# A change to a kernel

A Trainium2 kernel in Tile. Each change is traced through the code before it is run; then its result is given, and at the end why.

## The inputs

From the reference program:

~~~python
D_MODEL = 1024
BATCH = 1
SEQ = 256
DEPTH = 2
N_MIXERS = 2
N_POOL_GROUPS = 4
POOL_GROUP = D_MODEL // N_POOL_GROUPS
POOL_WINDOWS = (2, 4, 8, 16)
N_HEADS = 16
QK_NOPE = 64
QK_ROPE = 32
V_HEAD = 64
Q_LORA = D_MODEL // 4
KV_LORA = D_MODEL // 8
ROPE_THETA = 10000.0
D_FF = 11 * D_MODEL // 4
Q_BLOCK = 128
EPS = 1e-6
N_MOD = 9
N_POOL_LAYERS = (DEPTH + 1) // 2
N_MLA_LAYERS = DEPTH // 2
ATTN_SCALE = (QK_NOPE + QK_ROPE) ** -0.5
kernel_name = "hybrid_pool_mla_macaron_encoder"
_drawn_inputs = setup_inputs
def setup_inputs(seed: int = 0) -> dict:
    key = jax.random.key(seed)
    ks = jax.random.split(key, 20)
    n = jax.random.normal
    f32 = jnp.float32
    return {
        "x": n(ks[0], (BATCH, SEQ, D_MODEL), f32),
        "c": n(ks[1], (BATCH, D_MODEL), f32),
        "ada_w": n(ks[2], (DEPTH, D_MODEL, N_MOD * D_MODEL), f32) * (0.5 * D_MODEL ** -0.5),
        "ada_b": n(ks[3], (DEPTH, N_MOD * D_MODEL), f32) * 0.01,
        "norm_g": 1.0 + 0.05 * n(ks[4], (DEPTH, 6, D_MODEL), f32),
        "ffn_w_in": n(ks[5], (DEPTH, 2, D_MODEL, 2 * D_FF), f32) * D_MODEL ** -0.5,
        "ffn_w_out": n(ks[6], (DEPTH, 2, D_FF, D_MODEL), f32) * D_FF ** -0.5,
        "pool_w": n(ks[7], (N_POOL_LAYERS, N_POOL_GROUPS, POOL_GROUP, POOL_GROUP), f32) * POOL_GROUP ** -0.5,
        "pool_b": n(ks[8], (N_POOL_LAYERS, N_POOL_GROUPS, POOL_GROUP), f32) * 0.01,
        "pool_scale": 1.0 + 0.05 * n(ks[9], (N_POOL_LAYERS, D_MODEL), f32),
        "mla_w_in": n(ks[10], (N_MLA_LAYERS, D_MODEL, Q_LORA + KV_LORA + QK_ROPE), f32) * D_MODEL ** -0.5,
        "mla_q_norm": 1.0 + 0.05 * n(ks[11], (N_MLA_LAYERS, Q_LORA), f32),
        "mla_kv_norm": 1.0 + 0.05 * n(ks[12], (N_MLA_LAYERS, KV_LORA), f32),
        "mla_w_uq": n(ks[13], (N_MLA_LAYERS, Q_LORA, N_HEADS, QK_NOPE + QK_ROPE), f32) * Q_LORA ** -0.5,
        "mla_w_uk": n(ks[14], (N_MLA_LAYERS, KV_LORA, N_HEADS, QK_NOPE), f32) * KV_LORA ** -0.5,
        "mla_w_uv": n(ks[15], (N_MLA_LAYERS, KV_LORA, N_HEADS, V_HEAD), f32) * KV_LORA ** -0.5,
        "mla_w_o": n(ks[16], (N_MLA_LAYERS, N_HEADS * V_HEAD, D_MODEL), f32) * (N_HEADS * V_HEAD) ** -0.5,
    }
def setup_inputs(seed=0):
    import zlib
    import numpy as np
    out = dict(_drawn_inputs(seed))
    spreads = {}
    factors = {'pool_b': 4.215, 'mla_q_norm': 5.6}
    for name, (base, spread) in spreads.items():
        noise = np.random.default_rng([zlib.crc32(name.encode()), seed]).standard_normal(out[name].shape)
        drawn = base * np.exp(spread * noise) if base else spread * noise
        out[name] = __import__('jax').numpy.asarray(drawn.astype(out[name].dtype))
    for name, factor in factors.items():
        out[name] = (out[name] * factor).astype(out[name].dtype)
    return out
~~~

## The kernel

This version passes the check below. Parts that the changes do not touch are left out, as marked.

~~~python
import math
from contextlib import ExitStack
import numpy as np
import concourse.bass as bass
import concourse.tile as tile
from concourse import mybir
from concourse.masks import make_identity
from concourse._compat import with_exitstack
F32 = mybir.dt.float32
F32R = mybir.dt.float32r
AF = mybir.ActivationFunctionType
ALU = mybir.AluOpType
AX = mybir.AxisListType
P = 128
D = 1024
S = 256
NT = S // P
KD = D // P
DFF = 2816
CW = 256
NCH = DFF // CW
NMOD = 9
EPS = 1e-6
HEADS = 16
NG = 4
GW = D // NG
QL = 256
KVL = 128
WIN_COLS = QL + KVL + 64
N_HL = 12
N_RAW = 4
# ... lines 32 to 56 left out
):
    nc = tc.nc
    PSUM = bass.MemoryType.PSUM
    cpool = ctx.enter_context(tc.tile_pool(name="const", bufs=1))
    hlp = ctx.enter_context(tc.tile_pool(name="hl", bufs=N_HL))
    rawp = ctx.enter_context(tc.tile_pool(name="raw", bufs=N_RAW))
    rowp = ctx.enter_context(tc.tile_pool(name="row", bufs=2))
    smallp = ctx.enter_context(tc.tile_pool(name="small", bufs=2))
    statp = ctx.enter_context(tc.tile_pool(name="stat", bufs=4))
    psum = ctx.enter_context(tc.tile_pool(name="psum", bufs=2, space=PSUM))
    def hl_tile(name, dt=F32R):
        return hlp.tile([P, 2048], dt, tag="hl", name=name)
    def raw_tile(name):
        return rawp.tile([P, 2048], F32, tag="raw", name=name)
    def tr_tile(name):
        return psum.tile([P, 512], F32, tag="tr", name=name)
    def acc_tile(t, name):
        return psum.tile([P, 2, 512], F32, tag=f"acc{t}", name=name, bufs=1)
    def hT_tile(t, part, name):
        return rowp.tile([P, KD, P], F32R, tag=f"hT{part}{t}", name=name, bufs=1)
    def split(h, lo, src):
        nc.scalar.copy(h, src)
        nc.vector.tensor_sub(lo, src, h.bitcast(F32))
    def mm3(ps, lh, ll, rh, rl, first, last):
        nc.tensor.matmul(ps, lhsT=lh, rhs=rh, start=first, stop=False)
        nc.tensor.matmul(ps, lhsT=lh, rhs=rl, start=False, stop=False)
        nc.tensor.matmul(ps, lhsT=ll, rhs=rh, start=False, stop=last)
    c_col = cpool.tile([P, KD], F32, name="c_col")
    nc.sync.dma_start(c_col, c_in.rearrange("o (p k) -> p (o k)", k=KD))
    xt = [rowp.tile([P, D], F32, tag=f"x{t}", name=f"x{t}", bufs=1) for t in range(NT)]
    def load_x(t):
        nc.sync.dma_start(xt[t], x_in[0, t * P : (t + 1) * P, :])
    ident = cpool.tile([P, P], F32, name="ident")
    make_identity(nc, ident)
    ones = cpool.tile([P, P], F32, name="ones")
    nc.vector.memset(ones, 1.0)
    mhalf = cpool.tile([P, 1], F32, name="mhalf")
    nc.vector.memset(mhalf, -0.5)
    sc = cpool.tile([P, KD], F32, name="sc")
    nc.scalar.activation(sc, c_col, AF.Silu)
    cols = cpool.tile([P, 96 + 144 + 3], F32, name="cols")
    C_B = 96
    C_Q = 96 + 144
    C_KV = C_Q + 2
    def load_columns(parts, base):
        rows = smallp.tile([P, P], F32, tag="rows", name="rows", bufs=2)
        n = 0
        for ap in parts:
            r = ap.shape[0]
            nc.sync.dma_start(rows[n : n + r, :], ap)
            n += r
        def turn():
            ps = tr_tile("ps_cols")
            nc.tensor.transpose(ps[:, :n], rows[:n, :], ident[:n, :n])
            nc.vector.tensor_copy(cols[:, base : base + n], ps[:, :n])
        return turn
    turn_g = load_columns([norm_g.rearrange("l m (j p) -> (l m j) p", p=P)], 0)
    turn_b = load_columns([ada_b[0:1, :].rearrange("l (r p) -> (l r) p", p=P)], C_B)
    def load_columns_late():
        return load_columns(
            [
                ada_b[1:2, :].rearrange("l (r p) -> (l r) p", p=P),
                mla_q_norm.rearrange("l (r p) -> (l r) p", p=P),
                mla_kv_norm.rearrange("l (r p) -> (l r) p", p=P),
            ],
            C_B + 72,
        )
    class Bulk:
        def __init__(self):
            self.tasks = []
            self.loaded = 0
            self.highs = 0
            self.done = 0
            self.fin = []
            self.after = []
        def add(self, key, load, high, low, st=None):
            self.tasks.append((key, load, high, low, st))
        def index(self, key):
            return next((i for i, t in enumerate(self.tasks) if t[0] == key), -1)
        def raw(self, key):
            assert self.tasks[self.done][0] == key
            self.advance()
            self.done += 1
            self.highs = max(self.highs, self.done)
            return self.tasks[self.done - 1][4][0]
        def advance(self):
            while self.loaded < len(self.tasks) and self.loaded < self.done + N_RAW:
                self.tasks[self.loaded][1]()
                self.loaded += 1
        def high_to(self, i):
            while self.highs <= i:
                if self.tasks[self.highs][2] is not None:
                    self.tasks[self.highs][2]()
                self.highs += 1
        def step(self):
            self.advance()
            self.high_to(self.done)
            self.tasks[self.done][3]()
            self.done += 1
            self.advance()
        def high(self, key):
            i = self.index(key)
            assert i < self.done + N_RAW
            self.advance()
            self.high_to(i)
        def until(self, key):
            i = self.index(key)
            while self.done <= i:
                self.step()
        def soft(self, n):
            while n > 0 and self.done < len(self.tasks) and self.tasks[self.done][0][0] == "ada":
                self.step()
                n -= 1
        def finish_pe(self):
            self.after += [f() for f in self.fin]
            self.fin = []
        def finish(self):
            self.finish_pe()
            for f in self.after:
                f()
            self.after = []
    bulk = Bulk()
    def split_work(name, st, put, width=2048):
        def high():
            h = hl_tile(f"{name}H")
            nc.scalar.copy(h[:, :width], st[0][:, :width])
            st.append(h)
        def low():
            lo = hl_tile(f"{name}L")
            raw, h = st
            nc.vector.tensor_sub(lo[:, :width], raw[:, :width], h[:, :width].bitcast(F32))
            put(h, lo)
        return high, low
    mods = {}
    held = {}
    def ada_vector(layer, m, finish, hold=None, prefetch=None):
        st = {}
        wv = ada_w[layer].rearrange("(p k) n -> p k n", k=KD)
        def load(q):
            def go():
                if q == 1 and prefetch is not None:
                    prefetch()
                raw = raw_tile(f"ada{layer}{m}{q}")
                nc.sync.dma_start(
                    raw.rearrange("p (k n) -> p k n", k=2), wv[:, 2 * q : 2 * q + 2, m * D : (m + 1) * D]
                )
                st[q] = raw
            return go
        def compute(q):
            def go():
                rv = st.pop(q).rearrange("p (k n) -> p k n", k=2)
                if q == 0:
                    st["acc"] = rowp.tile([P, D], F32, tag="acc", name=f"aacc{layer}{m}")
                acc = st["acc"]
                for j in range(2):
                    ada_step(acc, rv[:, j, :], 2 * q + j)
                if q == 3:
                    if hold is None:
                        bulk.fin.append(lambda: finish(acc))
                    else:
                        held[hold] = lambda: finish(acc)
            return go
        return [(("ada", layer, m, q), load(q), None, compute(q)) for q in range(4)]
    def ada_half(layer, m, hf, accs):
        st = {}
        wv = ada_w[layer].rearrange("(p k) n -> p k n", k=KD)
        c0 = m * D + hf * 512
        def load(q):
            def go():
                raw = raw_tile(f"adah{m}{hf}{q}")
                nc.sync.dma_start(
                    raw.rearrange("p (k n) -> p k n", k=4), wv[:, 4 * q : 4 * q + 4, c0 : c0 + 512]
                )
                st[q] = raw
            return go
        def compute(q):
            def go():
                rv = st.pop(q).rearrange("p (k n) -> p k n", k=4)
                if m not in accs:
                    accs[m] = rowp.tile([P, D], F32, tag="acc", name=f"aacc{layer}{m}")
                acc = accs[m][:, hf * 512 : (hf + 1) * 512]
                for j in range(4):
                    ada_step(acc, rv[:, j, :], 4 * q + j)
                if q == 1:
                    bulk.fin.append(lambda: finish_cols(layer, m, range(hf * 4, hf * 4 + 4))(acc))
            return go
        return [(("adah", m, hf, q), load(q), None, compute(q)) for q in range(2)]
    def ada_step(acc, w, k):
        if k == 0:
            nc.vector.tensor_scalar(acc, w, sc[:, 0:1], None, op0=ALU.mult)
        else:
            nc.vector.scalar_tensor_tensor(acc, w, sc[:, k : k + 1], acc, op0=ALU.mult, op1=ALU.add)
    def finish_cols(layer, m, js=range(KD)):
        def go(acc):
            ps = tr_tile(f"ps_mod{layer}{m}")
            j0, n = js[0], len(js)
            for j in js:
                nc.tensor.matmul(
                    ps[:, j : j + 1],
                    lhsT=acc[:, (j - j0) * P : (j - j0 + 1) * P],
                    rhs=ones[:, 0:1],
                    start=True,
                    stop=True,
                )
            if (layer, m) not in mods:
                mods[layer, m] = cpool.tile([P, KD], F32, name=f"mod{layer}{m}")
            col = mods[layer, m][:, j0 : j0 + n]
            b = C_B + layer * 72 + m * KD + j0
            def after():
                nc.vector.tensor_add(col, ps[:, j0 : j0 + n], cols[:, b : b + n])
                if m % 3 == 1:
                    g = (layer * 6 + 2 * (m // 3)) * KD + j0
                    nc.vector.scalar_tensor_tensor(col, col, 1.0, cols[:, g : g + n], op0=ALU.add, op1=ALU.mult)
            return after
        return go
    def shift_scale(layer, sub):
        return ada_vector(layer, 3 * sub, finish_cols(layer, 3 * sub)) + ada_vector(
            layer, 3 * sub + 1, finish_cols(layer, 3 * sub + 1)
        )
    def gate(layer, sub, hold=None):
        m = 3 * sub + 2
        rows = []
        def prefetch():
            for hf in range(2):
                for ap in (
                    ada_b[layer : layer + 1, m * D + hf * 512 : m * D + (hf + 1) * 512],
                    norm_g[layer, 2 * sub + 1 : 2 * sub + 2, hf * 512 : (hf + 1) * 512],
                ):
                    r = rowp.tile([P, 512], F32, tag="bc", name="bc", bufs=4)
                    nc.sync.dma_start(r, ap.to_broadcast([P, 512]))
                    rows.append(r)
        def finish(acc):
            dst = rowp.tile([P, D], F32, tag="G", name=f"G{layer}{sub}", bufs=1)
            mods[layer, m] = dst
            pss = []
            for hf in range(2):
                ps = tr_tile(f"ps_row{layer}{m}{hf}")
                nc.tensor.matmul(ps, lhsT=ones, rhs=acc[:, hf * 512 : (hf + 1) * 512], start=True, stop=True)
                pss.append(ps)
            def after():
                for hf in range(2):
                    sl = slice(hf * 512, (hf + 1) * 512)
                    nc.vector.tensor_add(dst[:, sl], pss[hf], rows[2 * hf])
                    nc.vector.scalar_tensor_tensor(
                        dst[:, sl], dst[:, sl], 1.0, rows[2 * hf + 1], op0=ALU.add, op1=ALU.mult
                    )
            return after
        return ada_vector(layer, m, finish, hold, prefetch)
    def rstd(ss, k):
        ms = statp.tile([P, 1], F32, tag="ms", name="ms")
        nc.vector.scalar_tensor_tensor(ms, ss[:, 0:1], float(k * EPS), ss[:, 1:2], op0=ALU.add, op1=ALU.add)
        r = statp.tile([P, 1], F32, tag="r", name="r")
        nc.gpsimd.tensor_tensor(r, ms, mhalf, op=ALU.pow)
        return r
    def sumsq_half(ss, src, hf, scale):
        junk = rowp.tile([P, 512], F32, tag="junk", name="junk", bufs=1)
        nc.scalar.activation(
            junk, src[:, hf * 512 : (hf + 1) * 512], AF.Square, scale=scale, accum_out=ss[:, hf : hf + 1]
        )
    def post_norm(t, y, weight):
        ss = statp.tile([P, 2], F32, tag="ss", name="ss")
        for hf in range(2):
            sumsq_half(ss, y, hf, (1.0 / 32.0) / weight)
        return rstd(ss, 1.0 / (weight * weight))
    def post_add(t, y, r, G, last=False):
        tmp = rowp.tile([P, D], F32, tag="xr", name=f"tmp{t}")
        s2 = None if last else statp.tile([P, 2], F32, tag="ss", name="s2")
        for hf in range(2):
            sl = slice(hf * 512, (hf + 1) * 512)
            nc.vector.scalar_tensor_tensor(tmp[:, sl], y[:, sl], r, G[:, sl], op0=ALU.mult, op1=ALU.mult)
            nc.vector.tensor_add(xt[t][:, sl], xt[t][:, sl], tmp[:, sl])
            if last:
                nc.sync.dma_start(out[0, t * P : (t + 1) * P, sl], xt[t][:, sl])
            else:
                sumsq_half(s2, xt[t], hf, 1.0 / 32.0)
        return s2
    def post(t, y, weight, G, last=False):
        return post_add(t, y, post_norm(t, y, weight), G, last)
    def pre_xr(t, s2):
        r = rstd(s2, 1.0)
        xr = rowp.tile([P, D], F32, tag="xr", name=f"xr{t}")
        nc.scalar.activation(xr[:, 0:512], xt[t][:, 0:512], AF.Copy, scale=r)
        nc.vector.tensor_scalar(xr[:, 512:1024], xt[t][:, 512:1024], r, None, op0=ALU.mult)
        return xr
    def pre_half(t, hf, xr, hT, layer, sub, on_act):
        A, B = mods[layer, 3 * sub + 1], mods[layer, 3 * sub]
        hh, hl = hT
        ps = tr_tile(f"ps_h{t}{hf}")
        pv = ps.rearrange("p (j q) -> p j q", j=4)
        for j in range(4):
            kk = hf * 4 + j
            nc.tensor.transpose(pv[:, j, :], xr[:, kk * P : (kk + 1) * P], ident)
        h = rowp.tile([P, 512], F32, tag="hs", name=f"hs{t}{hf}", bufs=4)
        hv = h.rearrange("p (j q) -> p j q", j=4)
        bsl = slice(hf * 4, hf * 4 + 4)
        if on_act:
            for j in range(4):
                kk = hf * 4 + j
                nc.scalar.activation(
                    hv[:, j, :], pv[:, j, :], AF.Identity, bias=B[:, kk : kk + 1], scale=A[:, kk : kk + 1]
                )
        else:
            nc.vector.tensor_mul(hv, pv, A[:, bsl].unsqueeze(2).to_broadcast([P, 4, P]))
            nc.vector.tensor_add(hv, hv, B[:, bsl].unsqueeze(2).to_broadcast([P, 4, P]))
        def high():
            if on_act:
                nc.vector.tensor_copy(hh[:, bsl, :], hv)
            else:
                nc.scalar.copy(hh[:, bsl, :], hv)
        def low():
            nc.vector.tensor_sub(hl[:, bsl, :], hv, hh[:, bsl, :].bitcast(F32))
        return high, low, h
    def new_hT(t):
        return hT_tile(t, "H", f"hTH{t}"), hT_tile(t, "L", f"hTL{t}")
    def pre(t, xr, layer, sub):
        hT = new_hT(t)
        h0, l0, _ = pre_half(t, 0, xr, hT, layer, sub, True)
        h1, l1, _ = pre_half(t, 1, xr, hT, layer, sub, False)
        h0()
        h1()
        l0()
        l1()
        return hT
    def acc2d(a):
        return a.rearrange("p h n -> p (h n)")
    class FFN:
        def __init__(self, layer, fi):
            self.layer, self.fi = layer, fi
            self.wi, self.wo = {}, {}
            self.acc = {}
            self.st = {}
        def task_in(self, c, q):
            wi = ffn_w_in[self.layer, self.fi].rearrange("(k p) (u n) -> p k u n", p=P, u=2)
            st = []
            def load():
                raw = raw_tile(f"wi{c}{q}")
                rv = raw.rearrange("p (k u n) -> p k u n", k=4, u=2)
                for u in range(2):
                    nc.sync.dma_start(rv[:, :, u, :], wi[:, 4 * q : 4 * q + 4, u, c * CW : (c + 1) * CW])
                st.append(raw)
            def put(h, lo):
                self.wi[c, q] = (h.rearrange("p (k n) -> p k n", k=4), lo.rearrange("p (k n) -> p k n", k=4))
            return (("wi", self.layer, self.fi, c, q), load, *split_work(f"wi{c}{q}", st, put), st)
        def task_out(self, c):
            wo = ffn_w_out[self.layer, self.fi].rearrange("(a p) d -> p a d", p=P)
            st = []
            def load():
                raw = raw_tile(f"wo{c}")
                nc.sync.dma_start(raw.rearrange("p (a d) -> p a d", a=2), wo[:, 2 * c : 2 * c + 2, :])
                st.append(raw)
            def put(h, lo):
                self.wo[c] = (h.rearrange("p (a d) -> p a d", a=2), lo.rearrange("p (a d) -> p a d", a=2))
            return (("wo", self.layer, self.fi, c), load, *split_work(f"wo{c}", st, put))
        def plan(self, ada, first_chunk=0):
            ada = list(ada)
            slots = list(range(max(1, first_chunk - 1), NCH - 1))
            per = {c: len(ada) * (i + 1) // len(slots) - len(ada) * i // len(slots) for i, c in enumerate(slots)}
            seq = []
            take = lambda n: [ada.pop(0) for _ in range(min(n, len(ada)))]
            for c in range(first_chunk, NCH):
                if c == 2:
                    seq += [self.task_out(1)]
                seq += [self.task_in(c, 0), self.task_in(c, 1)]
                n = per.get(c - 1, 0)
                seq += take(n // 2)
                if c > 0 and c != 2:
                    seq += [self.task_out(c - 1)]
                seq += take(n - n // 2)
            seq += take(len(ada)) + [self.task_out(NCH - 1)]
            for t in seq:
                bulk.add(*t)
        def need_in(self, c, q):
            bulk.until(("wi", self.layer, self.fi, c, q))
        def high_in(self, c, q):
            bulk.high(("wi", self.layer, self.fi, c, q))
        def high_out(self, c):
            bulk.high(("wo", self.layer, self.fi, c))
        def need_out(self, c):
            bulk.until(("wo", self.layer, self.fi, c))
        def mm_in(self, ps, c, t, hT, ks):
            hh, hl = hT
            for k in ks:
                wh, wl = self.wi[c, k // 4]
                mm3(ps, hh[:, k, :], hl[:, k, :], wh[:, k % 4, :], wl[:, k % 4, :], k == 0, k == KD - 1)
        def act(self, ps, c, t):
            sil = smallp.tile([P, CW], F32, tag="sil", name=f"sil{c}{t}")
            nc.scalar.activation(sil, ps[:, 0:CW], AF.Silu)
            g = smallp.tile([P, CW], F32, tag="g", name=f"g{c}{t}")
            nc.vector.tensor_mul(g, ps[:, CW : 2 * CW], sil)
            self.st[c, t] = g
        def inn(self, c, t, hT):
            ps = psum.tile([P, 512], F32, tag="in", name=f"in{c}{t}")
            self.mm_in(ps, c, t, hT, range(KD))
            return ps
        def tr(self, c, t):
            g = self.st[c, t]
            ps = tr_tile(f"ps_g{c}{t}")
            for a in range(2):
                nc.tensor.transpose(ps[:, a * P : (a + 1) * P], g[:, a * P : (a + 1) * P], ident)
            gh = smallp.tile([P, 2, P], F32R, tag="gH", name=f"gH{c}{t}", bufs=3)
            gl = smallp.tile([P, 2, P], F32R, tag="gL", name=f"gL{c}{t}", bufs=3)
            split(gh, gl, ps[:, 0 : 2 * P].rearrange("p (a q) -> p a q", a=2))
            self.st[c, t] = (gh, gl)
        def outt(self, c, t):
            if t not in self.acc:
                self.acc[t] = acc_tile(t, f"acc{t}")
            acc = self.acc[t]
            gh, gl = self.st.pop((c, t))
            wh, wl = self.wo[c]
            for a in range(2):
                first, last = c == 0 and a == 0, c == NCH - 1 and a == 1
                for lhs, rhs, f, l in ((gh, wh, first, False), (gh, wl, False, False), (gl, wh, False, last)):
                    for hf in range(2):
                        nc.tensor.matmul(
                            acc[:, hf, :],
                            lhsT=lhs[:, a, :],
                            rhs=rhs[:, a, hf * 512 : (hf + 1) * 512],
                            start=f,
                            stop=l,
                        )
        def head(self, hT0, chain1):
            c1 = chain1()
            self.need_in(0, 1)
            ps = self.inn(0, 0, hT0)
            self.need_in(1, 0)
            next(c1)
            self.need_in(1, 1)
            self.high_out(0)
            self.act(ps, 0, 0)
            next(c1)
            self.need_out(0)
            next(c1)
            ps = self.inn(1, 0, hT0)
            self.tr(0, 0)
            hT1 = next(c1)
            self.act(ps, 1, 0)
            self.outt(0, 0)
            self.tr(1, 0)
            ps = self.inn(0, 1, hT1)
            self.need_out(1)
            self.act(ps, 0, 1)
            self.outt(1, 0)
            ps = self.inn(1, 1, hT1)
            self.need_in(2, 1)
            self.tr(0, 1)
            self.act(ps, 1, 1)
            self.outt(0, 1)
            self.pend_tr, self.pend_out = [(1, 1)], []
            return hT1
        def head_first(self, hT, h0, halves):
            pss = {}
            for c in range(3):
                raw = bulk.raw(("wi", self.layer, self.fi, c, 0)).rearrange("p (k n) -> p k n", k=4)
                if c > 0:
                    a = acc_tile(c - 1, f"first{c}")
                for t in range(NT):
                    pss[c, t] = psum.tile([P, 512], F32, tag="in", name=f"in0{t}") if c == 0 else a[:, t, :]
                    for k in range(4):
                        nc.tensor.matmul(
                            pss[c, t], lhsT=h0[t][:, k * P : (k + 1) * P], rhs=raw[:, k, :], start=k == 0, stop=False
                        )
                next(halves)
            def rest(c, t):
                self.need_in(c, 1)
                if c < 2:
                    self.high_in(c + 1, 1)
                if c == 0:
                    hh, hl = hT[t]
                    wh, wl = self.wi[0, 1]
                    for lh, w in ((hh, wh), (hl, wh), (hh, wl)):
                        for k in range(4, KD):
                            nc.tensor.matmul(
                                pss[c, t], lhsT=lh[:, k, :], rhs=w[:, k % 4, :], start=False,
                                stop=lh is hh and w is wl and k == KD - 1,
                            )
                else:
                    self.mm_in(pss[c, t], c, t, hT[t], range(4, KD))
                self.act(pss[c, t], c, t)
            rest(0, 0)
            rest(0, 1)
            rest(1, 0)
            self.tr(0, 0)
            rest(1, 1)
            self.tr(0, 1)
            self.need_out(0)
            rest(2, 0)
            self.tr(1, 0)
            self.outt(0, 0)
            self.tr(1, 1)
            rest(2, 1)
            self.need_out(1)
            self.outt(1, 0)
            self.tr(2, 0)
            self.outt(0, 1)
            self.need_in(3, 1)
            self.outt(1, 1)
            self.pend_tr, self.pend_out = [(2, 1)], [(2, 0)]
        def unit(self, c, t, hT):
            ps = self.inn(c, t, hT)
            if t == 0:
                self.need_in(c + 1, 1)
                bulk.soft(1)
            else:
                self.need_out(c)
                bulk.soft(1)
            self.act(ps, c, t)
            self.tr(*self.pend_tr[0])
            self.pend_out.append(self.pend_tr.pop(0))
            self.pend_tr.append((c, t))
            if len(self.pend_out) > 1:
                self.outt(*self.pend_out.pop(0))
            bulk.finish()
        def body(self, c0, hT):
            for c in range(c0, NCH - 2):
                for t in range(NT):
                    self.unit(c, t, hT[t])
        def tail(self, hT, post0, pre0, after, next_weights):
            c9, c10 = NCH - 2, NCH - 1
            self.unit(c9, 0, hT[0])
            self.need_out(c9)
            self.unit(c10, 0, hT[0])
            while len(self.pend_out) > 1:
                self.outt(*self.pend_out.pop(0))
            ps = self.inn(c9, 1, hT[1])
            self.need_out(c10)
            self.tr(c10, 0)
            self.act(ps, c9, 1)
            bulk.finish()
            self.outt(c9, 0)
            self.outt(c10, 0)
# ... lines 587 to 589 left out
            s2 = post0(self.acc[0])
            self.act(ps, c10, 1)
            self.outt(c9, 1)
            xr = after(s2)
            self.tr(c10, 1)
            res = pre0(xr)
            self.outt(c10, 1)
            return res
    pool_st = {}
    def pool_task():
        st = []
        def load():
            raw = raw_tile("pw")
            nc.sync.dma_start(
                raw.rearrange("p (k n) -> p k n", n=GW), pool_w[0].rearrange("g (a p) n -> p (g a) n", p=P)
            )
            st.append(raw)
        def put(h, lo):
            pool_st["w"] = (h.rearrange("p (k n) -> p k n", k=KD), lo.rearrange("p (k n) -> p k n", k=KD))
        bulk.add(("pw",), load, *split_work("pw", st, put))
    def pool_consts():
        mx = hl_tile("mix", F32)
        nc.sync.dma_start(mx.rearrange("p (a n) -> p a n", a=NT), mix.rearrange("(a p) n -> p a n", p=P))
        bs = hl_tile("poolbs", F32)
        nc.sync.dma_start(bs[0:1, 0:D], pool_b[0:1].rearrange("l g n -> l (g n)"))
        nc.sync.dma_start(bs[:, D : 2 * D], pool_scale[0:1, :].to_broadcast([P, D]))
        pool_st.update(mix=mx.rearrange("p (a g n) -> p a g n", a=NT, g=NG), bs=bs, z=hl_tile("poolz", F32))
    def pool_map(t, hT):
        hh, hl = hT
        wh, wl = pool_st["w"]
        z = pool_st["z"][:, t * D : (t + 1) * D]
        for hf in range(2):
            ps = psum.tile([P, 512], F32, tag="in", name=f"z{t}{hf}")
# ... lines 623 to 634 left out
    def pool_bias(t):
        acc = acc_tile(t, f"accp{t}")
        for hf in range(2):
            nc.tensor.matmul(
                acc[:, hf, :],
                lhsT=ones[0:1, :],
                rhs=pool_st["bs"][0:1, hf * 512 : (hf + 1) * 512],
                start=True,
                stop=False,
            )
        return acc
    def pool_mix(acc, t, tt):
        for g in range(NG):
            nc.tensor.matmul(
                acc[:, g // 2, (g % 2) * GW : (g % 2 + 1) * GW],
                lhsT=pool_st["mix"][:, tt, g, t * P : (t + 1) * P],
                rhs=pool_st["z"][:, tt * D + g * GW : tt * D + (g + 1) * GW],
                start=False,
                stop=tt == NT - 1 and g % 2 == 1,
            )
    def pool_scale_rows(t, acc):
        if "y" not in pool_st:
            pool_st["y"] = hl_tile("pooly", F32)
        y = pool_st["y"][:, t * D : (t + 1) * D]
        av = acc2d(acc)
        for hf in range(2):
            sl = slice(hf * 512, (hf + 1) * 512)
            nc.vector.tensor_mul(y[:, sl], av[:, sl], pool_st["bs"][:, D + hf * 512 : D + (hf + 1) * 512])
        return y
    mla = {}
    def mla_tasks():
        wv = mla_w_in.rearrange("(k p) n -> p k n", p=P)
        n_in = 4 * WIN_COLS
        def add(key, fill, width, put):
            st = []
            def load():
                raw = raw_tile(key)
                fill(raw)
                st.append(raw)
            bulk.add((key,), load, *split_work(key, st, put, width))
# ... lines 675 to 689 left out
        def fill_ukv(raw):
            nc.sync.dma_start(raw[:, 0:1024], mla_w_uk)
            nc.sync.dma_start(raw[:, 1024:2048], mla_w_uv)
# ... lines 693 to 712 left out
    def mla_consts():
        mla["qtab"] = cpool.tile([P, 2, S], F32, name="qtab_sb")
        mla["ktab"] = cpool.tile([P, NT, 64], F32, name="ktab_sb")
        nc.sync.dma_start(mla["qtab"], qtab)
        nc.sync.dma_start(mla["ktab"], ktab)
    def mla_latents(t, hT):
        hh, hl = hT
        ps = psum.tile([P, 512], F32, tag="in", name=f"lat{t}")
        for k in range(KD):
            wh, wl = mla["win", k // 4]
            mm3(ps[:, :WIN_COLS], hh[:, k, :], hl[:, k, :], wh[:, k % 4, :], wl[:, k % 4, :], k == 0, k == KD - 1)
        return lambda: mla_latents_norm(t, ps)
    def mla_latents_norm(t, ps):
        junk = rowp.tile([P, 512], F32, tag="junk", name="junk", bufs=1)
        ss = statp.tile([P, 2], F32, tag="ss", name="ss")
        nc.scalar.activation(junk[:, :QL], ps[:, :QL], AF.Square, scale=QL**-0.5, accum_out=ss[:, 0:1])
        nc.scalar.activation(junk[:, :KVL], ps[:, QL : QL + KVL], AF.Square, scale=KVL**-0.5, accum_out=ss[:, 1:2])
        cn = rowp.tile([P, 512], F32, tag="hs", name=f"cn{t}", bufs=4)
        kr = statp.tile([P, 64], F32, tag="kr", name="kr", bufs=2)
# ... lines 732 to 737 left out
        ms = statp.tile([P, 2], F32, tag="ms2", name="ms2")
        nc.vector.tensor_scalar(ms, ss, EPS, None, op0=ALU.add)
        r = statp.tile([P, 2], F32, tag="r2", name="r2")
# ... lines 741 to 744 left out
    def mla_latT(t, cn):
# ... lines 746 to 756 left out
        cs = rowp.tile([P, 512], F32, tag="hs", name=f"cs{t}", bufs=4)
# ... lines 758 to 766 left out
    def mla_values(t):
# ... lines 768 to 770 left out
        v = rowp.tile([P, D], F32, tag=f"hTH{t}", name=f"v{t}", bufs=1)
        for hf in range(2):
            sl = slice(hf * 512, (hf + 1) * 512)
            wsl = slice(1024 + hf * 512, 1024 + (hf + 1) * 512)
            ps = psum.tile([P, 512], F32, tag="in", name=f"v{t}{hf}")
# ... lines 776 to 781 left out
    def mla_heads(during):
# ... lines 783 to 794 left out
        st = {}
        LATE = HEADS - 3
        def pe_k(h):
            pr = h // 2
            ps = tr_tile(f"ps_k{pr}")
            wsl = slice(pr * P, (pr + 1) * P)
            mm3(ps[:, :S], uh[:, wsl], ul[:, wsl], ckh, ckl, True, True)
            st["k", pr] = ps
        def k_split(h):
            pr, s = h // 2, (h // 2) % 2
            ps = st.pop(("k", pr))
            for o in range(2):
                b = slice(o * 64, o * 64 + 64)
                split(kt[b, s, o, 0, :], kt[b, s, o, 1, :], ps[b, :S])
        def pe_q(h):
            ps = tr_tile(f"ps_q{h}")
            wsl = slice(h * P, (h + 1) * P)
            for k in range(2):
                wh, wl = mla["uq", k]
                mm3(ps[:, :S], wh[:, wsl], wl[:, wsl], cqh[:, k, :], cql[:, k, :], k == 0, k == 1)
            st["q", h] = ps
        def q_mod(h):
            qm = smallp.tile([P, S], F32, tag="g", name=f"qm{h}")
            nc.vector.tensor_mul(qm, st["q", h][:, :S], mla["qtab"][:, h % 2, :])
            st["q", h] = qm
        def q_high(h):
            qh = smallp.tile([P, S], F32R, tag="gH", name=f"qh{h}", bufs=3)
            nc.scalar.copy(qh, st["q", h])
            st["qh", h] = qh
        def q_low(h):
            ql = smallp.tile([P, S], F32R, tag="gL", name=f"ql{h}", bufs=3)
            nc.vector.tensor_sub(ql, st["q", h], st["qh", h].bitcast(F32))
            st["q", h] = (st.pop(("qh", h)), ql)
        def pe_s(h):
            s = (h // 2) % 2
            qh, ql = st.pop(("q", h))
            ps = psum.tile([P, 512], F32, tag="in", name=f"s{h}")
            for t in range(NT):
                ts = slice(t * P, (t + 1) * P)
                mm3(
                    ps[:, t * S : (t + 1) * S], qh[:, ts], ql[:, ts], kt[:, s, h % 2, 0, :], kt[:, s, h % 2, 1, :],
                    True, True,
                )
            st["s", h] = ps
        def s_max(h):
            nm = statp.tile([P, 2], F32, tag="nm", name=f"nm{h}")
            nc.vector.reduce_max(nm, st["s", h].rearrange("p (t k) -> p t k", t=2), axis=AX.X, negate=True)
            st["nm", h] = nm
        def s_exp(h):
            ps, nm = st.pop(("s", h)), st.pop(("nm", h))
            p = rowp.tile([P, 512], F32, tag="bc", name=f"p{h}", bufs=4)
            sm = statp.tile([P, 2], F32, tag="sm", name=f"sm{h}")
            for t in range(NT):
                nc.scalar.activation(
                    p[:, t * S : (t + 1) * S], ps[:, t * S : (t + 1) * S], AF.Exp, bias=nm[:, t : t + 1],
                    accum_out=sm[:, t : t + 1],
                )
            st["p", h] = (p, sm)
        def p_norm(h):
            p, sm = st["p", h]
            rs = statp.tile([P, 2], F32, tag="rs", name=f"rs{h}")
            nc.vector.reciprocal(rs, sm)
            nc.scalar.activation(p[:, 0:S], p[:, 0:S], AF.Copy, scale=rs[:, 0:1])
            nc.vector.tensor_scalar(p[:, S : 2 * S], p[:, S : 2 * S], rs[:, 1:2], None, op0=ALU.mult)
            st["p", h] = p
        def pe_pt(h):
            p = st.pop(("p", h))
            ps = accA[:, h % 2, :] if h < LATE else tr_tile(f"pt{h}")
            pv = ps.rearrange("p (k q) -> p k q", k=2)
            for kk in range(2):
                for t in range(NT):
                    nc.tensor.transpose(
                        pv[:, kk, t * P : (t + 1) * P], p[:, t * S + kk * P : t * S + (kk + 1) * P], ident
                    )
            st["pt", h] = ps
        def pt_copy(h):
            pT = rowp.tile([P, 2, S], F32, tag="xr", name=f"pT{h}")
            nc.scalar.copy(pT, st.pop(("pt", h)).rearrange("p (k q) -> p k q", k=2))
            st["pT", h] = pT
        def pe_pv(h):
            pT = st.pop(("pT", h))
            pr = h // 2
            ps = accB[:, h % 2, 0:S] if h < LATE else psum.tile([P, 512], F32, tag="in", name=f"pv{h}")[:, 0:S]
            for kk in range(2):
                nc.tensor.matmul(
                    ps, lhsT=mla["v", kk][:, pr * P : (pr + 1) * P], rhs=pT[:, kk, :], start=kk == 0, stop=kk == 1
                )
            st["o", h] = ps
        def o_high(h):
            b = slice((h % 2) * 64, (h % 2) * 64 + 64)
            nc.scalar.copy(oTh[b, h // 2, :], st["o", h][b, :])
        def o_low(h):
            b = slice((h % 2) * 64, (h % 2) * 64 + 64)
            nc.vector.tensor_sub(oTl[b, h // 2, :], st.pop(("o", h))[b, :], oTh[b, h // 2, :].bitcast(F32))
        def on(i, lag, f):
            if 0 <= i - lag < HEADS:
                f(i - lag)
        for i in range(HEADS + 5):
            even = lambda f: (lambda h: f(h) if h % 2 == 0 else None)
            on(i, 2, p_norm)
            on(i, 1, q_low)
# ... lines 896 to 909 left out
    def mla_out(t):
# ... lines 911 to 913 left out
        for j in range(KD):
            wh, wl = mla["wo", j // 2]
            for lhs, rhs, f, l in (
                (oTh, wh, j == 0, False),
                (oTh, wl, False, False),
                (oTl, wh, False, j == KD - 1),
            ):
                for hf in range(2):
                    nc.tensor.matmul(
                        acc[:, hf, :],
                        lhsT=lhs[:, j, ts],
                        rhs=rhs[:, j % 2, hf * 512 : (hf + 1) * 512],
                        start=f,
                        stop=l,
                    )
        return acc
    f0, f2, f3, f5 = FFN(0, 0), FFN(0, 1), FFN(1, 0), FFN(1, 1)
    nop = lambda *a: None
    accs = {}
    first = ada_half(0, 0, 0, accs) + ada_half(0, 1, 0, accs)
    first[2] = (*first[2][:1], lambda go=first[2][1]: (go(), load_x(0)), *first[2][2:])
    h01, h11 = ada_half(0, 0, 1, accs), ada_half(0, 1, 1, accs)
    w00 = f0.task_in(0, 0)
    first += [(w00[0], lambda go=w00[1]: (go(), load_x(1)), *w00[2:])]
    first += [h01[0], f0.task_in(1, 0), h01[1], f0.task_in(2, 0), *h11]
    first += [f0.task_in(c, 1) for c in range(3)] + [f0.task_out(0), f0.task_out(1)]
    for t_ in first:
        bulk.add(*t_)
    f0.plan(shift_scale(0, 1) + gate(0, 0) + shift_scale(0, 2) + gate(0, 1, hold="pool"), first_chunk=3)
    pool_task()
    f2.plan(gate(0, 2) + shift_scale(1, 0) + shift_scale(1, 1))
    f3.plan(gate(1, 0) + shift_scale(1, 2) + gate(1, 1, hold="mla"))
    mla_tasks()
    f5.plan(gate(1, 2))
    def first_rstd(t):
        s2 = statp.tile([P, 2], F32, tag="ss", name="s2")
        for hf in range(2):
            sumsq_half(s2, xt[t], hf, 1.0 / 32.0)
        return s2
    def chain1_of(y, weight, G, layer, sub):
        def gen():
            r = post_norm(1, y, weight)
            yield
            s2 = post_add(1, y, r, G)
            yield
            xr = pre_xr(1, s2)
            yield
            yield pre(1, xr, layer, sub)
        return gen
    def ffn(f, hT0, chain1, layer, sub, nlayer, nsub, next_weights):
        hT1 = f.head(hT0, chain1)
        f.body(2, [hT0, hT1])
        return ffn_tail(f, [hT0, hT1], layer, sub, nlayer, nsub, next_weights)
    def ffn_tail(f, hT, layer, sub, nlayer, nsub, next_weights):
        G = lambda: mods[layer, 3 * sub + 2]
        return f.tail(
            hT,
            lambda acc: post(0, acc2d(acc), 0.5, G()),
            lambda xr: pre(0, xr, nlayer, nsub),
            lambda s2: pre_xr(0, s2),
            next_weights,
        )
    bulk.until(("adah", 0, 0, 1))
    turn_g()
    turn_b()
    bulk.finish_pe()
    bulk.until(("adah", 1, 0, 0))
    s20 = first_rstd(0)
    xr0 = pre_xr(0, s20)
    bulk.until(("adah", 1, 0, 1))
    s21 = first_rstd(1)
    xr1 = pre_xr(1, s21)
    bulk.finish()
    hT = [new_hT(0), new_hT(1)]
    parts = [pre_half(t, 0, xr, hT[t], 0, 0, t == 1) for t, xr in enumerate((xr0, xr1))]
    def first_halves():
        bulk.until(("adah", 0, 1, 0))
        for high, low, _ in parts:
            high()
            low()
        yield
        bulk.until(("adah", 0, 1, 1))
        bulk.finish_pe()
        yield
        bulk.until(("adah", 1, 1, 1))
        bulk.finish()
        late = [pre_half(t, 1, xr, hT[t], 0, 0, t == 0) for t, xr in enumerate((xr0, xr1))]
        f0.high_in(0, 1)
        for high, _, _ in late:
            high()
        for _, low, _ in late:
            low()
        yield
    f0.head_first(hT, [p[2] for p in parts], first_halves())
    turn_late = load_columns_late()
    f0.unit(3, 0, hT[0])
    f0.unit(3, 1, hT[1])
    turn_late()
    f0.body(4, hT)
    def to_pool():
        bulk.until(("pw",))
    hT0 = ffn_tail(f0, hT, 0, 0, 0, 1, to_pool)
    pool_consts()
    s2 = post(1, acc2d(f0.acc[1]), 0.5, mods[0, 2])
    pool_map(0, hT0)
    accp0 = pool_bias(0)
    pool_mix(accp0, 0, 0)
    held["pool"]()()
    xr = pre_xr(1, s2)
    hT1 = pre(1, xr, 0, 1)
    accp1 = pool_bias(1)
    pool_mix(accp1, 1, 0)
    f2.need_in(0, 1)
    pool_map(1, hT1)
    pool_mix(accp0, 0, 1)
    pool_mix(accp1, 1, 1)
    y0 = pool_scale_rows(0, accp0)
    s2 = post(0, y0, 1.0, mods[0, 5])
    xr = pre_xr(0, s2)
    hT0 = pre(0, xr, 0, 2)
    y1 = pool_scale_rows(1, accp1)
    def next_f3():
        f3.need_in(0, 1)
    hT0 = ffn(f2, hT0, chain1_of(y1, 1.0, mods[0, 5], 0, 2), 0, 2, 1, 0, next_f3)
    def next_mla():
        bulk.until(("mwi1",))
        mla_consts()
# ... lines 1041 to 1045 left out
    held["mla"]()()
    xr = pre_xr(1, s2)
    cn0 = cn0()
    hT1 = pre(1, xr, 1, 1)
    mla_latT(0, cn0)
    cn1 = mla_latents(1, hT1)
# ... lines 1052 to 1056 left out
    def during(i):
        if i == 1:
            bulk.until(("mwo0",))
        elif i == HEADS:
            bulk.until(("mwo1",))
        elif i == HEADS + 1:
            bulk.until(("mwo2",))
        elif i == HEADS + 2:
            bulk.until(("mwo3",))
    mla_heads(during)
    acc0 = mla_out(0)
    r = post_norm(0, acc2d(acc0), 1.0)
    f5.need_in(0, 0)
    s2 = post_add(0, acc2d(acc0), r, mods[1, 5])
    xr = pre_xr(0, s2)
    f5.need_in(0, 1)
    acc1 = mla_out(1)
# ... lines 1074 to 1100 left out
_INS = [
# ... lines 1102 to 1105 left out
def kernel(**inputs):
# ... lines 1107 to 1111 left out
    wi = host["mla_w_in"][0]
# ... lines 1113 to 1124 left out
    for name in _INS:
        a = np.ascontiguousarray(host[name])
        arrays[f"in_{name}_dram"] = a
        args.append(
            nc.dram_tensor(f"in_{name}_dram", a.shape, mybir.dt.from_np(a.dtype), kind="ExternalInput").ap()
        )
    args.append(nc.dram_tensor("out_0_dram", (1, S, D), F32, kind="ExternalOutput").ap())
# ... lines 1132 to 1136 left out
~~~

## The check

Each version is built for the chip and then run in the instruction-level simulator with its race detector on. The run must end, and the outputs must be finite and agree with the reference within bounds. A version can fail by a data race, a semaphore race, a deadlock, NaN or inf, wrong values, a read of memory that it has not written, or a refusal by the build. The simulator fills memory that was never written with NaN and refuses most reads of bytes that still belong to an earlier tile. Tile gives a tile its slot at its first write; tiles of one tag take their slots in the order in which the code first writes them, while other ready work may be reordered; a deadlock over slots is found when the kernel is built. The race detector takes semaphore waits and drains, with what follows from them, as order. Queue order serves between TensorE's matmuls and transposes, except in the row-tile case below; on another engine it does not order a compute instruction's write after an earlier compute instruction's read, whatever the distance. It also counts as data races, when nothing orders them, two engines on one PSUM bank and 32-partition quadrant, reads included; two matmuls from different row tiles of one tiling mode into one bank and quadrant; and two Pool instructions in which different Q7 cores both read or both write the same 16 partitions, the cores being counted from each operand's start partition. A wait on an engine's compute instruction covers its earlier compute instructions. Most reads of SBUF or PSUM bytes last written under another tensor's name are refused, padding included.

## Change 1, to the kernel above

~~~diff
--- before.py
+++ after.py
@@ -129,18 +129,15 @@
             self.done = 0
             self.fin = []
             self.after = []
-        def add(self, key, load, high, low, st=None):
-            self.tasks.append((key, load, high, low, st))
+        def add(self, key, load, high, low):
+            self.tasks.append((key, load, high, low))
         def index(self, key):
             return next((i for i, t in enumerate(self.tasks) if t[0] == key), -1)
-        def raw(self, key):
-            assert self.tasks[self.done][0] == key
-            self.advance()
-            self.done += 1
-            self.highs = max(self.highs, self.done)
-            return self.tasks[self.done - 1][4][0]
         def advance(self):
-            while self.loaded < len(self.tasks) and self.loaded < self.done + N_RAW:
+            while self.loaded < len(self.tasks):
+                out = sum(t[3] is not None for t in self.tasks[self.done : self.loaded])
+                if out >= N_RAW:
+                    break
                 self.tasks[self.loaded][1]()
                 self.loaded += 1
         def high_to(self, i):
@@ -151,13 +148,14 @@
         def step(self):
             self.advance()
             self.high_to(self.done)
-            self.tasks[self.done][3]()
+            if self.tasks[self.done][3] is not None:
+                self.tasks[self.done][3]()
             self.done += 1
             self.advance()
         def high(self, key):
             i = self.index(key)
-            assert i < self.done + N_RAW
             self.advance()
+            assert i < self.loaded
             self.high_to(i)
         def until(self, key):
             i = self.index(key)
@@ -338,14 +336,16 @@
         nc.scalar.activation(xr[:, 0:512], xt[t][:, 0:512], AF.Copy, scale=r)
         nc.vector.tensor_scalar(xr[:, 512:1024], xt[t][:, 512:1024], r, None, op0=ALU.mult)
         return xr
-    def pre_half(t, hf, xr, hT, layer, sub, on_act):
+    def turn_half(t, hf, xr):
+        ps = tr_tile(f"ps_h{t}{hf}")
+        for j in range(4):
+            kk = hf * 4 + j
+            nc.tensor.transpose(ps[:, j * P : (j + 1) * P], xr[:, kk * P : (kk + 1) * P], ident)
+        return ps
+    def mod_half(t, hf, ps, hT, layer, sub, on_act):
         A, B = mods[layer, 3 * sub + 1], mods[layer, 3 * sub]
         hh, hl = hT
-        ps = tr_tile(f"ps_h{t}{hf}")
         pv = ps.rearrange("p (j q) -> p j q", j=4)
-        for j in range(4):
-            kk = hf * 4 + j
-            nc.tensor.transpose(pv[:, j, :], xr[:, kk * P : (kk + 1) * P], ident)
         h = rowp.tile([P, 512], F32, tag="hs", name=f"hs{t}{hf}", bufs=4)
         hv = h.rearrange("p (j q) -> p j q", j=4)
         bsl = slice(hf * 4, hf * 4 + 4)
@@ -370,8 +370,8 @@
         return hT_tile(t, "H", f"hTH{t}"), hT_tile(t, "L", f"hTL{t}")
     def pre(t, xr, layer, sub):
         hT = new_hT(t)
-        h0, l0, _ = pre_half(t, 0, xr, hT, layer, sub, True)
-        h1, l1, _ = pre_half(t, 1, xr, hT, layer, sub, False)
+        h0, l0, _ = mod_half(t, 0, turn_half(t, 0, xr), hT, layer, sub, True)
+        h1, l1, _ = mod_half(t, 1, turn_half(t, 1, xr), hT, layer, sub, False)
         h0()
         h1()
         l0()
@@ -385,18 +385,26 @@
             self.wi, self.wo = {}, {}
             self.acc = {}
             self.st = {}
+        def load_in(self, raw, c, q):
+            wi = ffn_w_in[self.layer, self.fi].rearrange("(k p) (u n) -> p k u n", p=P, u=2)
+            rv = raw.rearrange("p (k u n) -> p k u n", k=4, u=2)
+            for u in range(2):
+                nc.sync.dma_start(rv[:, :, u, :], wi[:, 4 * q : 4 * q + 4, u, c * CW : (c + 1) * CW])
         def task_in(self, c, q):
-            wi = ffn_w_in[self.layer, self.fi].rearrange("(k p) (u n) -> p k u n", p=P, u=2)
             st = []
             def load():
                 raw = raw_tile(f"wi{c}{q}")
-                rv = raw.rearrange("p (k u n) -> p k u n", k=4, u=2)
-                for u in range(2):
-                    nc.sync.dma_start(rv[:, :, u, :], wi[:, 4 * q : 4 * q + 4, u, c * CW : (c + 1) * CW])
+                self.load_in(raw, c, q)
                 st.append(raw)
             def put(h, lo):
                 self.wi[c, q] = (h.rearrange("p (k n) -> p k n", k=4), lo.rearrange("p (k n) -> p k n", k=4))
-            return (("wi", self.layer, self.fi, c, q), load, *split_work(f"wi{c}{q}", st, put), st)
+            return (("wi", self.layer, self.fi, c, q), load, *split_work(f"wi{c}{q}", st, put))
+        def task_in_whole(self, c, q):
+            def load():
+                raw = hl_tile(f"wi{c}{q}", F32)
+                self.load_in(raw, c, q)
+                self.wi[c, q] = raw.rearrange("p (k n) -> p k n", k=4)
+            return (("wi", self.layer, self.fi, c, q), load, None, None)
         def task_out(self, c):
             wo = ffn_w_out[self.layer, self.fi].rearrange("(a p) d -> p a d", p=P)
             st = []
@@ -506,20 +514,17 @@
         def head_first(self, hT, h0, halves):
             pss = {}
             for c in range(3):
-                raw = bulk.raw(("wi", self.layer, self.fi, c, 0)).rearrange("p (k n) -> p k n", k=4)
                 if c > 0:
                     a = acc_tile(c - 1, f"first{c}")
                 for t in range(NT):
                     pss[c, t] = psum.tile([P, 512], F32, tag="in", name=f"in0{t}") if c == 0 else a[:, t, :]
                     for k in range(4):
                         nc.tensor.matmul(
-                            pss[c, t], lhsT=h0[t][:, k * P : (k + 1) * P], rhs=raw[:, k, :], start=k == 0, stop=False
+                            pss[c, t], lhsT=h0[t][:, k * P : (k + 1) * P], rhs=self.wi[c, 0][:, k, :],
+                            start=k == 0, stop=False,
                         )
-                next(halves)
+                    next(halves)
             def rest(c, t):
-                self.need_in(c, 1)
-                if c < 2:
-                    self.high_in(c + 1, 1)
                 if c == 0:
                     hh, hl = hT[t]
                     wh, wl = self.wi[0, 1]
@@ -531,24 +536,33 @@
                             )
                 else:
                     self.mm_in(pss[c, t], c, t, hT[t], range(4, KD))
-                self.act(pss[c, t], c, t)
+            self.need_in(0, 1)
             rest(0, 0)
+            self.need_in(1, 1)
+            self.act(pss[0, 0], 0, 0)
             rest(0, 1)
+            self.act(pss[0, 1], 0, 1)
+            self.need_in(2, 1)
             rest(1, 0)
             self.tr(0, 0)
+            self.act(pss[1, 0], 1, 0)
+            self.need_out(0)
             rest(1, 1)
             self.tr(0, 1)
-            self.need_out(0)
+            self.act(pss[1, 1], 1, 1)
             rest(2, 0)
             self.tr(1, 0)
+            self.act(pss[2, 0], 2, 0)
+            self.need_out(1)
             self.outt(0, 0)
             self.tr(1, 1)
             rest(2, 1)
-            self.need_out(1)
+            self.act(pss[2, 1], 2, 1)
+            self.need_in(3, 0)
             self.outt(1, 0)
             self.tr(2, 0)
+            self.need_in(3, 1)
             self.outt(0, 1)
-            self.need_in(3, 1)
             self.outt(1, 1)
             self.pend_tr, self.pend_out = [(2, 1)], [(2, 0)]
         def unit(self, c, t, hT):
@@ -931,11 +945,12 @@
     nop = lambda *a: None
     accs = {}
     first = ada_half(0, 0, 0, accs) + ada_half(0, 1, 0, accs)
-    first[2] = (*first[2][:1], lambda go=first[2][1]: (go(), load_x(0)), *first[2][2:])
+    with_load = lambda t, f: (t[0], lambda: (t[1](), f()), *t[2:])
+    first[2] = with_load(first[2], lambda: load_x(0))
+    first[3] = with_load(first[3], lambda: load_x(1))
     h01, h11 = ada_half(0, 0, 1, accs), ada_half(0, 1, 1, accs)
-    w00 = f0.task_in(0, 0)
-    first += [(w00[0], lambda go=w00[1]: (go(), load_x(1)), *w00[2:])]
-    first += [h01[0], f0.task_in(1, 0), h01[1], f0.task_in(2, 0), *h11]
+    w0 = [f0.task_in_whole(c, 0) for c in range(3)]
+    first += [w0[0], h01[0], w0[1], h01[1], w0[2], *h11]
     first += [f0.task_in(c, 1) for c in range(3)] + [f0.task_out(0), f0.task_out(1)]
     for t_ in first:
         bulk.add(*t_)
@@ -983,26 +998,33 @@
     bulk.until(("adah", 1, 0, 1))
     s21 = first_rstd(1)
     xr1 = pre_xr(1, s21)
+    hT = [new_hT(0), new_hT(1)]
+    turned = [turn_half(0, 0, xr0)]
     bulk.finish()
-    hT = [new_hT(0), new_hT(1)]
-    parts = [pre_half(t, 0, xr, hT[t], 0, 0, t == 1) for t, xr in enumerate((xr0, xr1))]
+    turned += [turn_half(1, 0, xr1)]
+    parts = [mod_half(t, 0, ps, hT[t], 0, 0, t == 1) for t, ps in enumerate(turned)]
     def first_halves():
         bulk.until(("adah", 0, 1, 0))
+        yield
         for high, low, _ in parts:
             high()
             low()
         yield
+        yield
         bulk.until(("adah", 0, 1, 1))
-        bulk.finish_pe()
+        bulk.finish()
         yield
         bulk.until(("adah", 1, 1, 1))
+        f0.high_in(0, 1)
+        late = [turn_half(0, 1, xr0)]
         bulk.finish()
-        late = [pre_half(t, 1, xr, hT[t], 0, 0, t == 0) for t, xr in enumerate((xr0, xr1))]
-        f0.high_in(0, 1)
+        late += [turn_half(1, 1, xr1)]
+        late = [mod_half(t, 1, ps, hT[t], 0, 0, t == 0) for t, ps in enumerate(late)]
         for high, _, _ in late:
             high()
         for _, low, _ in late:
             low()
+        yield
         yield
     f0.head_first(hT, [p[2] for p in parts], first_halves())
     turn_late = load_columns_late()
~~~

### Trace

1. The hunks, in order.
- `Bulk`: `add` takes four fields, `raw` goes, and `advance` counts only tasks whose low field is not None. `step` skips a None low, and `high` asserts `i < self.loaded`. This touches the tags raw and hl.
- `pre_half` becomes `turn_half` (tag tr, PSUM) plus `mod_half` (tag hs, 4 slots); `pre` calls both.
- `FFN`: `load_in` is factored out, and `task_in_whole` loads a chunk as F32 into tag hl (12 slots).
- `head_first`: the rhs is `self.wi[c, 0]`, `next(halves)` runs per `t`, and `act` and the `need_*` calls are separated from `rest`.
- The first task list: `with_load` hangs x0 and x1 on tasks 2 and 3, and the whole tasks are interleaved.
- Prologue: one transpose half goes before `bulk.finish()`, the generator has more yields, and a `finish_pe` becomes `finish`.

2. Tuple shapes. `ada_half`, `ada_vector`, `task_in`, `task_out`, `task_in_whole` and the pool task each give key, load, high, low. `with_load` rebuilds `(t[0], lambda, *t[2:])`, also four. Its `t` and `f` are parameters, so there is no late binding. The printed `bulk.add((key,), load, *split_work(...))` in mla_tasks gives four.

3. Task indices: 0 and 1 are m0 hf0 q0,q1. 2 and 3 are m1 hf0. 4 is W0, 5 is m0 hf1 q0, 6 is W1, 7 is m0 hf1 q1, 8 is W2. 9 and 10 are m1 hf1, and 11 to 13 are wi01, wi11, wi21. 14 and 15 are wo0, wo1; 16 and 17 are wi30, wi31.

4. Loads by hand. With done=0, tasks 0..3 fill four raw slots, loaded=4. With done=1, raw out is 3, so 4 (hl) and 5 (raw) load, loaded=6. With done=2, loaded=8, and with done=3, loaded=10. With done=4, raw out is 5,7,9, so 10 loads and loaded=11. Each new raw tile comes in code after the compute of the one whose slot it needs. Four raw tiles is the most outstanding.

5. Is `self.wi[c, 0]` set before `head_first` reads it? `bulk.until(("adah", 1, 0, 1))` leaves done=4, so 4, 6 and 8 have run `load`, which sets the dict entry and queues the DMAs. Both `u` halves fill 4*2*256 = 2048 columns. The view `"p (k n) -> p k n", k=4` is 512 wide, as the raw view was. Both operands are F32, as before. The bytes are written under the same tile name that is read.

6. Does anything unpack a whole chunk as `wh, wl`? `mm_in` runs `range(4, KD)` for c=1,2, giving `k // 4` = 1. The c=0 branch uses `self.wi[0, 1]`. Later units start at c=3, whose chunks are split.

7. Generator count. `head_first` calls `next(halves)` 3*2 = 6 times. The generator has yields after the until of m0 hf1 q0, after the highs and lows, a bare one, after `bulk.finish()`, and two at the end: 6. No StopIteration arises. All of the late work happens at the fifth call, before `rest`.

8. Steps inside: `until(("adah", 0, 1, 0))` steps 4 and 5, and for 4 the None fields are skipped. done=6, and 11 loads. `until(("adah", 0, 1, 1))` steps 6,7: done=8, and 12 loads. `until(("adah", 1, 1, 1))` steps 8..10: done=11, loaded=15. `f0.high_in(0, 1)` has i=11 < 15, and highs is 11, so exactly wi01H is made.
`head` in f2 calls `high_out(0)` with wo0 next after wi11; it is within the loaded four.

9. Tag tr has two slots, and this is the hard place. First writes in code order: ps_cols g, ps_cols b, ps_mod00 (from `finish_pe`), ps_h00 (`turned = [turn_half(0, 0, xr0)]`), ps_mod01 (in `bulk.finish()`), ps_h10. When the code writes ps_mod01, ps_mod00 is still unread, because `for f in self.after: f()` comes after `self.finish_pe()`. ps_h00 is unread until `mod_half`. Three tiles want two slots: a cycle?
The reader of ps_mod00 is `nc.vector.tensor_add(col, ps[:, j0 : j0 + n], cols[:, b : b + n])`. It needs the ps_mod00 matmuls, cols from `turn_b`, and a const tile of its own name. None of these depends on ps_mod01 or on a later tr tile. It is a VectorE instruction that is ready while the TensorE write is held, and ready work may be placed ahead. It then frees the slot for ps_mod01. This closes without a cycle, but only through reordering.

10. Next, ps_h10 needs a slot. The afters of m0 and m1 free ps_mod01's, and if ps_h00's is wanted instead, `mod_half(0, ...)` needs only ps_h00 and the mods. Neither case needs ps_h10. In the late half, `bulk.finish()` at the fourth call already read the hf1 ps_mod00. There ps_h01 and ps_mod01 take two slots, the after frees one, and ps_h11 takes it.

11. Mods halves. `finish_cols` for hf1 writes columns 4..7 under the existing tile. m=1 reads `cols[:, g : g + n]`, written by `turn_g`. The late `mod_half` reads columns 4..7 after `bulk.finish()` in code, so both mods exist. The first `mod_half` reads 0..3, after the first `finish`.

12. Row tags: hs has 2 + 2 = 4 tiles against 4 slots, and the first two are held by `h0` to c=2. xr has xr0 and xr1 in 2 slots, and no third before `rest`. The acc tag holds accs[0] and accs[1]; the next user is an ada vector after wi31, once the finishes are traced.

13. Tag hl: W0..W2 are each live to their own c's matmuls, W2 to the c=2 ones. Order after: 01H,01L,11H,11L,21H,21L,o0H,o0L,o1H make 12 with the W tiles. o1L waits on a release, and the W tiles are last read earlier in code, before any `rest`. No cycle.

14. `rest` and `act`. Every (c,t) for c 0..2, t 0..1 gets one `rest` before its `act`, and an `act` before its `tr` (the last `tr(2,1)` stays in pend_tr). Weights: `need_in(0, 1)` before rest(0,·), `need_in(1, 1)` and `need_in(2, 1)` before rest(1,0), `need_out(0)` and `need_out(1)` before outt(0,0).
Tag g, 2 slots: act(1,0) follows tr(0,0), act(1,1) follows tr(0,1), act(2,0) follows tr(1,0), act(2,1) follows tr(1,1). Tags gH and gL, 3 slots: tr 00, 01, 10, then outt(0,0) before tr(1,1), and outt(1,0) before tr(2,0). They fit.

15. PSUM: tr 2 + in 2 + acc0 2 + acc1 2 = 8 banks. `first1` (acc0) is read by act(1,0) and act(1,1), both before outt(0,0) first writes the new acc0. `first2` (acc1) is read by act(2,0) and act(2,1), both before outt(0,1). Each pss has its own bank with one `start`, at k=0. Intervening transposes go to tr banks, so no flag clears an open group; the Trainium skill's PSUM page confines the clearing to one 2 KiB bank.

16. x loads: `load_x(1)` runs with task 3's load, long before `first_rstd(1)`. No engine changed for any vector or scalar instruction, and `mod_half` still has one PSUM tensor input.

17. Unseen: parts of tail, mla_heads, mla_latT, mla_latents_norm, mla_out, mla_tasks, mla_values, pool_map, kernel and _shape_constants are left out. The printed lines leave no caller of `pre_half` or `bulk.raw`.

18. Weighing: no value, flag or count is altered, and all orders come from Tile's own tracking. The riskiest new access is the first write of ps_mod01 with ps_mod00 and ps_h00 unread. It is closed by the `tensor_add` in `after`, which is ready independently. A deadlock at the build is the remaining risk; the forecast is a pass.

Verdict before the run: it passes the check (chance of passing: 85 in 100).

### Result

The version passed the check.

## Why change 1 passed

A near version deadlocked:

~~~text
DeadlockException: Deadlock detected!
Tile ps_mod01_193 (needed by I-194, InstMatmult from kernel.py::252) is waiting for a slot of tag 'tr' of pool 'psum' (bufs=2); all of that tag's slots are held by ps_h00_183, ps_h10_188.
Tile wi01_219 (needed by I-220, InstDMACopy from kernel.py::392) is waiting for a slot of tag 'raw' of pool 'raw' (bufs=4); all of that tag's slots are held by adah010_116, adah011_125, adah110_147, adah111_165.
If the tiles on a line above must be live at the same time, raise bufs= for their tag or give some of them another tag.
  line 1153, in kernel: with _tile.TileContext(nc) as tc, tc.manual_schedule():
~~~

From that version to this one:

~~~diff
--- before.py
+++ after.py
@@ -1000,6 +1000,7 @@
     xr1 = pre_xr(1, s21)
     hT = [new_hT(0), new_hT(1)]
-    turned = [turn_half(t, 0, xr) for t, xr in enumerate((xr0, xr1))]
+    turned = [turn_half(0, 0, xr0)]
     bulk.finish()
+    turned += [turn_half(1, 0, xr1)]
     parts = [mod_half(t, 0, ps, hT[t], 0, 0, t == 1) for t, ps in enumerate(turned)]
     def first_halves():
@@ -1012,12 +1013,12 @@
         yield
         bulk.until(("adah", 0, 1, 1))
-        bulk.finish_pe()
+        bulk.finish()
         yield
         bulk.until(("adah", 1, 1, 1))
         f0.high_in(0, 1)
-        late = [turn_half(t, 1, xr) for t, xr in enumerate((xr0, xr1))]
-        late = [lambda t=t, ps=ps: mod_half(t, 1, ps, hT[t], 0, 0, t == 0) for t, ps in enumerate(late)]
+        late = [turn_half(0, 1, xr0)]
         bulk.finish()
-        late = [f() for f in late]
+        late += [turn_half(1, 1, xr1)]
+        late = [mod_half(t, 1, ps, hT[t], 0, 0, t == 0) for t, ps in enumerate(late)]
         for high, _, _ in late:
             high()
~~~

The risk lies in tag `tr`, which has two PSUM slots. The printed code and the message decide it: a tile keeps its slot until its reader has run, and slots go out in the order of first writes.

Here that order is ps_mod00, ps_h00, ps_mod01, ps_h10, because `bulk.finish()` stands between `turned = [turn_half(0, 0, xr0)]` and `turned += [turn_half(1, 0, xr1)]`. ps_mod01 takes the slot that ps_mod00's `nc.vector.tensor_add(col, ...)` frees. That add needs no later `tr` tile, and it comes first in `bulk.after`. ps_h10 then takes ps_mod01's slot.

The near version turned both halves before `bulk.finish()`. ps_h00 and ps_h10 held both slots, as the message says. Their only readers are in `mod_half`, which needs `mods[layer, 3 * sub + 1]`, whose value comes from ps_mod01. That closes the cycle. The raw line is likely a consequence: the computes that would free adah010, adah011, adah110 and adah111 come later in the code than the blocked `mod_half`.

The late half had the same pattern for ps_h01, ps_h11 and the second ps_mod01. The split around its `bulk.finish()` avoids it; the near version stopped earlier, so that cycle was not run.

On a chip. No chip run of this version is shown, and a pass in the simulator leaves that open.

The trace in hindsight. The forecast was right. Step 9 decided it: it found the three tiles on two slots and named the add that frees ps_mod00. Step 10 closed ps_h10 and the late half.

The "only through reordering" of step 9 holds across engines alone: the add must run before the ps_mod01 matmul that the code writes ahead of it. The add sits on VectorE and the held matmul on TensorE, and `bulk.after` lists the m=0 add before the m=1 add, so each engine can keep its own code order.

The load counts in steps 4 and 8 (loaded 4, 6, 8, 10, 11, then 15), the six yields in step 7 and the twelve hl tiles in step 13 recount correctly. The result settles the slot doubt in step 18. Step 17 lists left-out parts and finds no printed caller of `pre_half` or `bulk.raw`.

To carry over. When transposes are moved ahead of the matmuls that produce their scale and shift, list the first writes of the shared PSUM tag in code order and check that, whenever a tile waits, at least one of the tiles holding its slots has readers that need no tile still waiting for one.
